# A change to a kernel

A Trainium2 kernel in raw Bass. Each change is traced through the code before it is run; then its result is given, and at the end why.

## The inputs

From the reference program:

~~~python
D_MODEL = 1024
BATCH = 1
SEQ = 256
DEPTH = 2
HEAD_DIM = 64
GROUP_W = D_MODEL // 4
MIX_W = 4 * GROUP_W
DIFF_HEADS = GROUP_W // HEAD_DIM
DIFF_QK_DIM = HEAD_DIM // 2
CONV_W = GROUP_W
CONV_KERNEL = 31
GMLP_HEADS = GROUP_W // HEAD_DIM
GMLP_W = GROUP_W
CHUNK = 128
FOX_HEADS = GROUP_W // HEAD_DIM
FOX_W = GROUP_W
D_FF = ((8 * D_MODEL // 3 + 127) // 128) * 128
Q_BLOCK = 128
N_MOD = 9
EPS = 1e-6
NEG_INF = -1e30
DIFF_Q0 = 0
DIFF_K0 = DIFF_Q0 + DIFF_HEADS * 2 * DIFF_QK_DIM
DIFF_V0 = DIFF_K0 + DIFF_HEADS * 2 * DIFF_QK_DIM
CONV0 = DIFF_V0 + DIFF_HEADS * HEAD_DIM
GMLP0 = CONV0 + 2 * CONV_W
FOX_Q0 = GMLP0 + 2 * GMLP_W
FOX_K0 = FOX_Q0 + FOX_W
FOX_V0 = FOX_K0 + FOX_W
FOX_F0 = FOX_V0 + FOX_W
IN_COLS = FOX_F0 + FOX_HEADS
DIL_GROUPS = ((128, 1), (512, 4), (2048, 16))
HEADS_PER_DIL_GROUP = 4
N_HEADS_A = HEADS_PER_DIL_GROUP * len(DIL_GROUPS)
N_HEADS_B = 6
N_HEADS_C = 6
N_HEADS = N_HEADS_A + N_HEADS_B + N_HEADS_C
MIX_WIDTH = N_HEADS * HEAD_DIM
def setup_inputs(seed=0):
    out = dict(first_inputs(seed))
    for name, value in second_inputs(seed + 1).items():
        if name != "x":
            out[name + "_2"] = value
    return out
def setup_inputs(seed=0):
    import zlib
    import numpy as np
    out = dict(_drawn_inputs(seed))
    spreads = {}
    factors = {'diff_qk_g': 7.763,
     'diff_out_g': 5.028,
     'conv_b': 7.022,
     'conv_norm_g': 5.49,
     'conv_norm_b': 8.0,
     'gmlp_norm_g': 8.0,
     'gmlp_norm_b': 8.0,
     'gmlp_bs': 3.074,
     'fox_qk_g': 8.0}
    for name, (base, spread) in spreads.items():
        noise = np.random.default_rng([zlib.crc32(name.encode()), seed]).standard_normal(out[name].shape)
        drawn = base * np.exp(spread * noise) if base else spread * noise
        out[name] = jnp.asarray(drawn.astype(out[name].dtype))
    for name, factor in factors.items():
        out[name] = (out[name] * factor).astype(out[name].dtype)
    return out
~~~

## The kernel

This version passes the check below. Parts that the changes do not touch are left out, as marked.

~~~python
from contextlib import ExitStack
import math
import numpy as np
import concourse.bass as bass
from concourse import mybir
F32 = mybir.dt.float32
F32R = mybir.dt.float32r
ALU = mybir.AluOpType
ACT = mybir.ActivationFunctionType
AX = mybir.AxisListType
P = 128
D = 1024
S = 256
L = 2
KT = D // P
# ... lines 16 to 40 left out
    at, parts = {}, []
    def put(name, a):
        at[name] = sum(p.shape[1] for p in parts)
# ... lines 44 to 58 left out
        for half in (0, 8):
# ... lines 60 to 72 left out
    before = (k < q).astype(np.float32)
    before = np.concatenate([before[:P, :], before[P:, P:]], axis=1)
# ... lines 75 to 94 left out
        self.part, self.layer, self.count = "pre", None, {}
    def layers(self, block):
        for layer in range(L):
# ... lines 98 to 100 left out
        self.layer = None
# ... lines 102 to 108 left out
    def step(self, mark=None, sem=None, by=1):
        s = sem or self.own
        self.count[s.name] = self.count.get(s.name, 0) + by
        if mark:
            self.plan.marks[self.part, mark] = (s.name, self.part, self.count[s.name])
        return by
# ... lines 115 to 120 left out
    def at(self, mark=None):
        if mark is None:
            return self._value(self.own.name, self.part, self.count.get(self.own.name, 0))
        if not self.old.marks:
            return 1
        for part in PARTS[PARTS.index(self.part)::-1]:
            if (part, mark) in self.old.marks:
                return self._value(*self.old.marks[part, mark])
        raise KeyError(mark)
    def _chunks(self, phase, n, one, two):
        layer = self.layer or 0
# ... lines 132 to 134 left out
    def freed(self, phase, i, before=False):
# ... lines 136 to 152 left out
FF_PARTS = ((0, 6), (6, 6), (12, 5), (17, 5))
DN_PARTS = ((0, 8), (8, 8), (16, 8), (24, 8))
# ... lines 155 to 174 left out
        layer, c = layer - 1, c + ADA_CHUNKS
# ... lines 176 to 181 left out
Z_UNITS = (("ca", (0, 1), 768, False), ("cg", (2, 3), 1024, False), ("dq", (4,), 0, False), ("dk", (5,), 256, False),
# ... lines 183 to 193 left out
AFTER_F2, AFTER_DN = ("f1", "z2 0"), ("z2 1", "final")
# ... lines 195 to 198 left out
def k_tiles(phase, i):
    if phase in ("f1out", "f2out"):
        return FF_PARTS[i % 4]
    if phase == "dn":
        return DN_PARTS[i % 4]
    if phase[0] == "z" and i < 4:
        return 4 * (i % 2), 4
    return 0, 8
# ... lines 207 to 209 left out
def out_bank(g, c):
    return 2 - 2 * (g % 2) + c
class Head:
    def __init__(self, name, kind, maps, out_tile, half):
        self.name, self.kind, self.maps, self.out_tile, self.half = name, kind, maps, out_tile, half
# ... lines 215 to 228 left out
def place_heads(heads):
    n = {"two banks": 0, "four banks": 0, "stick banks": 0, "tp": 0, "pb": 0, "ps": 0}
    banks = {"two banks": (2, 3), "four banks": (2, 3, 0, 1), "stick banks": (2, 3, 4, 5), "pb": (4, 5)}
    last = {}
# ... lines 233 to 237 left out
        before = last.get((kind, i))
        last[kind, i] = frees
# ... lines 240 to 260 left out
def build(nc, dram, out, at, old):
    plan = Plan()
    with ExitStack() as ctx:
# ... lines 264 to 267 left out
        bank = ctx.enter_context(nc.psum_tensor("bank", [P, 8, 512], F32))
        ring = sb("ring", RING, 8, 256)
        w_hi, w_lo = sb("w_hi", 2, 8, 256, dtype=F32R), sb("w_lo", 2, 8, 256, dtype=F32R)
# ... lines 271 to 278 left out
        der = sb("der", 64)
# ... lines 280 to 344 left out
        vector_done, pool_done = sem("vector_done"), sem("pool_done")
# ... lines 346 to 368 left out
        def _(sp):
# ... lines 370 to 375 left out
            def ada_fill(layer, c):
                n = ada_sums(layer, c)
                if (layer, c) == (0, ADA_FIRST + 1):
                    sp.wait_ge(tensor_done, eng.at("first ada 1"))
# ... lines 380 to 447 left out
            def ffn(s, w_in, w_out, layer):
                for p in range(PAIRS):
                    if s == "f1" and layer == 0 and p > 0:
                        next(params, None)
                    for r in range(2):
# ... lines 453 to 455 left out
                        if s == "f1" and layer == 0 and (p, r) == (1, 1):
                            sp.wait_ge(tensor_done, eng.at("first ada row 3"))
# ... lines 458 to 461 left out
                for i in range(16):
# ... lines 463 to 465 left out
                    k0, nk = FF_PARTS[i % 4]
                    fill(s + "out", i, nk, chunk(w_out, layer, k0, nk, 256 * (i // 4)))
            for layer in eng.layers("one"):
                ffn("f1", dram["ffn1_w_in"], dram["ffn1_w_out"], layer)
                for _, chunks, col, _ in Z_UNITS:
                    for j, i in enumerate(chunks):
                        nk = 8 // len(chunks)
                        fill("z", i, nk, chunk(dram["w_in"], layer, nk * j, nk, col))
# ... lines 474 to 476 left out
            for layer in eng.layers("two"):
                for _, chunks, col, _ in Z2_UNITS:
                    for j, i in enumerate(chunks):
                        nk = 8 // len(chunks)
                        fill("z2", i, nk, chunk(dram["w_in_2"], layer, nk * j, nk, col))
# ... lines 482 to 488 left out
                for i in range(16):
                    k0, nk = DN_PARTS[i % 4]
                    fill("dn", i, nk, chunk(dram["w_down_2"], layer, k0, nk, 256 * (i // 4)))
# ... lines 492 to 498 left out
        def _(pool):
            eng = Engine(pool, pool_done, plan, old)
            def split(phase, i):
                r, q = slot_of(phase, i), split_slot(phase, i)
                for half, done in enumerate((weights_split, weights_free[r])):
                    k0, n = halves(phase, i)[half]
                    ks = slice(half * 4, half * 4 + n)
                    pool.wait_ge(weights_rounded, eng.split_chunk(phase, i) * 2 + half + 1)
                    pool.tensor_tensor(w_lo[:, q, ks], ring[:, r, k0:k0 + n], w_hi[:, q, ks], ALU.subtract) \
                        .then_inc(done, 1)
# ... lines 509 to 512 left out
            for layer in eng.layers("two"):
                for phase in ("z2", "up", "dn"):
# ... lines 515 to 518 left out
        def _(pe):
            eng = Engine(pe, tensor_done, plan, old)
            mm = pe.matmul
# ... lines 522 to 529 left out
            def terms(out, w, w_lo, x, x_lo, token_major, start, stop):
                for i, (a, b) in enumerate(((w, x), (w, x_lo), (w_lo, x))):
                    if token_major:
                        a, b = b, a
                    last = mm(out, a, b, start=start and i == 0, stop=stop and i == 2)
                return last
# ... lines 536 to 540 left out
            def product(phase, chunks, outs, token_major=False, free=(), first=None, part=(0, 1)):
                for by, mark in free:
# ... lines 543 to 546 left out
                for i in chunks:
                    q = split_slot(phase, i)
                    for half, (k0, n) in enumerate(halves(phase, i)):
# ... lines 550 to 552 left out
                        for k in range(n if first else 0):
                            kx, kw = k_tiles(phase, i)[0] + k0 + k, half * 4 + k
                            pe.wait_ge(scalar_done, eng.at(f"hi {first} {kx}"))
                            for c in range(2):
                                ws = cols(c)[0]
                                mm(outs[c], w_hi[:, q, kw, ws], hn[:, kx], start=kx == 0 and c == 0, stop=False)
                                mm(outs[c], w_lo[:, q, kw, ws], hn[:, kx], start=False, stop=False)
                            pe.wait_ge(vector_done, eng.at(f"split {first} {kx}"))
                            for c in range(2):
                                last = mm(outs[c], w_hi[:, q, kw, cols(c)[0]], hn_lo[:, kx],
                                          start=False, stop=kx == KT - 1 and c == 1)
                        for c, k in [] if first else [(c, k) for c in range(2) for k in range(n)]:
                            ws, xs = cols(c)
                            kx, kw = k_tiles(phase, i)[0] + k0 + k, half * 4 + k
                            last = terms(outs[c], w_hi[:, q, kw, ws], w_lo[:, q, kw, ws], hn[:, kx, xs],
# ... lines 568 to 574 stand in the diff
                    if last_x and i == chunks[-1]:
                        pe.wait_ge(parts_done, eng.at(last_x))
                    for half, (k0, n) in enumerate(halves(phase, i)):
                        half_ready(phase, i, half)
                        for c in range(2):
                            if i == chunks[0] and half == 0:
# ... lines 581 to 590 stand in the diff
                            elif half and i == chunks[-1]:
                                last.then_inc(tensor_done, eng.step(done))
            def plain_product(phase, i, x, outs, done, ks=(), free=(), ready={}, begun=()):
                s = slot_of(phase, i)
                ks = ks or [k for k in range(KT) if k not in begun]
                ends = len(ks) + len(begun) == KT
                for c in range(2):
                    for by, mark in free[c:c + 1]:
                        pe.wait_ge(by, eng.at(mark))
                    if c == 0:
                        pe.wait_ge(weights_in[s], eng.arrived(phase, i))
                    for j, k in enumerate(ks):
                        if c == 0 and k in ready:
                            pe.wait_ge(vector_done, eng.at(ready[k]))
                        last = mm(outs[c], ring[:, s, k, c * P:(c + 1) * P], x[:, k, :],
                                  start=not begun and j == 0, stop=ends and j == len(ks) - 1)
                    if ends and c == 1:
                        last.then_inc(weights_free[s], 1)
                    elif ends:
                        last.then_inc(tensor_done, eng.step(done))
            def norm_sum(n):
                pe.wait_ge(vector_done, eng.at(f"added {n} 5"))
                mm(norm_total, ones, square_sum[:], start=True, stop=False)
                for k in (6, 7):
                    pe.wait_ge(scalar_done, eng.at(f"square {n} {k}"))
                    last = mm(norm_total, ones, square[:, k % 2], start=False, stop=(k == 7))
                last.then_inc(tensor_done, eng.step(f"sum {n}"))
            def ada_reduce(layer, c):
                n, col = ada_sums(layer, c), ada_column(c)
                pe.wait_ge(ada_summed, n + 1)
                for j in range(4):
                    js = slice(j * P, (j + 1) * P)
                    last = mm(bank[:, 7, col + j:col + j + 1], ada_acc[:, n % 2, js], ones[:, 0:1], start=True, stop=True)
                last.then_inc(ada_reduced, 1)
            def ada_fold(layer, batch):
# ... lines 626 to 632 left out
                for q in range(4):
                    last = mm(bank[:, 7, 4 * c:4 * (c + n)], tab("fold", P, 96 - 32 * q), sums[:, q],
# ... lines 635 to 644 left out
            for k in range(KT):
                last = mm(norm_total, ones, x_squares[:, k], start=(k == 0), stop=(k == KT - 1))
            last.then_inc(tensor_done, eng.step("sum f1"))
            def ada_product(c, parts):
                k = 0
                for i, nk in parts:
                    pe.wait_ge(first_ada_in[i], 16)
                    for j in range(nk):
                        last = mm(bank[0:1, 1, :], cond[:, k:k + 1], first_ada[i][:, j], start=(k == 0), stop=(k == KT - 1))
                        k += 1
                last.then_inc(tensor_done, eng.step(f"first ada row {c}"))
            def ada_turn(c):
                pe.wait_ge(scalar_done, eng.at(f"ada row {c}"))
                col = ada_column(c)
                for j in range(4):
                    last = mm(bank[:, 7, col + j:col + j + 1], ada_row[:, c // 2, j * P:(j + 1) * P], ones[0:1, 0:1],
                              start=True, stop=True)
                last.then_inc(tensor_done, eng.step(f"first ada {c}"))
# ... lines 663 to 668 left out
            for l in range(L):
                for j in range(4):
                    turn(bank[:, 6 * l, j * P:(j + 1) * P], rows_ws[:, l, j], f"ws turned {l}" if j == 3 else None)
            ada_turn(1)
            ada_reduce(0, 0)
            ada_product(3, ((3, 4), (4, 4)))
            ada_reduce(0, 2)
            ada_turn(3)
            def ffn(s, layer, following):
                for p in range(PAIRS):
                    for r in range(2):
                        b = bank[:, 2 * (p % 2) + r].rearrange("p (c s) -> p c s", c=2)
                        free = ((silu_done, f"{s} hi {p - 2}") if r else (parts_done, f"{s} gated {p - 2}"),)
                        product(s + "in", (2 * p + r,), (b[:, 0], b[:, 1]), first=s if p == r == 0 else None,
                                free=free if p >= 2 else ())
                    if (s, p) in (("f1", 9), ("f2", 8)):
# ... lines 685 to 691 stand in the diff
            def stick_scores(b, q, k):
                mm(b[:, 0:256], k[:, 0:P], q, start=True, stop=False, skip_group_check=True)
                mm(b[:, 256:384], k[:, P:S], q[:, P:S], start=False, stop=False, skip_group_check=True)
                for c0 in (0, 256):
                    last = mm(b[:, c0:c0 + P], ident_r[:], unseen[:], start=False, stop=c0 > 0, skip_group_check=True)
                return last
            def scores(hd, q, k, maps=(0, 1)):
                for m, (qi, ki, _, _) in enumerate(hd.maps):
                    if m not in maps:
                        continue
                    sbk, free = hd.sb[m]
                    if free:
                        pe.wait_ge(done_by(free), eng.at(free))
# ... lines 705 to 707 left out
                    else:
                        fox = hd.kind == "fox"
                        for c0, c1, n in ((0, P, P), (P, SCW, S)):
                            qq = slice(0, P) if c0 == 0 else slice(P, S)
                            last = mm(b[:, c0:c1], q[:, qi, qq], k[:, ki, 0:n], start=True, stop=not fox)
                            if fox:
                                last = mm(b[:, c0:c1], fa[:, qi, qq], fb[:, 0:n], start=False, stop=True)
                    last.then_inc(tensor_done, eng.step(f"scores {hd.name} {m}"))
            def turned(hd, q, k, tile):
                if hd.kind == "stick":
                    b, sp_ = bank[:, hd.sb[0][0]], tile[:, hd.tp[1][0], :]
                    pe.wait_ge(vector_done, eng.at(f"sp {hd.name}"))
                    mm(b[:, 0:256], tab("neg_suffix"), sp_[:, 0:256], start=False, stop=False, skip_group_check=True)
                    mm(b[:, 128:256], tab("neg_ones"), sp_[:, 256:384], start=False, stop=False, skip_group_check=True)
                    mm(b[:, 256:384], tab("neg_suffix"), sp_[:, 256:384], start=False, stop=True, skip_group_check=True) \
# ... lines 723 to 725 left out
                for m in range(len(hd.pb)):
                    pb, free = hd.pb[m]
                    if free:
                        pe.wait_ge(scalar_done, eng.at(free))
# ... lines 730 to 732 left out
            def outputs(hd, v, tt, evacuated):
# ... lines 734 to 737 left out
                for m in range(n):
                    pe.wait_ge(scalar_done, eng.at(f"copied {hd.name} {m}"))
                    vt = hd.maps[m][2]
                    p_ = tt[:, hd.ps[m][0]]
                    mm(b[:, 0:S], v[:, 0, vt * P:(vt + 1) * P], p_[:, 0:S], start=(m == 0), stop=False)
                    last = mm(b[:, P:S], v[:, 1, vt * P:(vt + 1) * P], p_[:, S:SCW], start=False, stop=(m == n - 1))
                last.then_inc(tensor_done, eng.step(f"out {hd.name}"))
            def attention(heads, q_of, tile, tt, filler):
                for i in range(len(heads) + STEPS_AFTER):
# ... lines 747 to 755 left out
                    for j, hd in enumerate(heads):
                        if j + lag(heads, j) + 1 == i:
                            outputs(hd, q_of(hd)[2], tt,
                                    f"heads {heads[0].name} {hd.pair - 2}" if hd.pair >= 2 else None)
            for layer in eng.layers("one"):
# ... lines 761 to 771 left out
                def z_unit(i):
                    name, chunks, _, tm = Z_UNITS[i]
                    b = bank[:, i % 4].rearrange("p (c s) -> p c s", c=2)
                    product("z", chunks, (b[:, 0], b[:, 1]), token_major=tm,
                            first="z" if i == 0 else None,
                            free=(z_free[name],) if name in z_free else ())
                def group_sum(name, group, b):
                    pe.wait_ge(scalar_done, eng.at(f"{name} squares"))
                    mm(bank[:, b], tab(group), qs[:, 0 if name in ("dq", "fq", "od") else 1, :],
# ... lines 781 to 794 left out
                for k in range(KT):
                    last = terms(bank[:, 4, 0:S], wf_hi[:, k], wf_lo[:, k], hn[:, k], hn_lo[:, k], False,
# ... lines 797 to 802 left out
                for j in range(4):
                    for c in range(2):
                        last = mm(bank[:, j // 2].rearrange("p (a c s) -> p a c s", a=2, c=2)[:, j % 2, c],
# ... lines 806 to 811 left out
                def between(i, rest):
# ... lines 813 to 816 left out
                    if i == 5:
                        pe.wait_ge(vector_done, eng.at("max d3 1"))
                        for j in range(2):
                            last = mm(bank[:, 0, 0:S], ones, cv[:, j, :], start=(j == 0), stop=(j == 1))
                        last.then_inc(tensor_done, eng.step("conv mean"))
                    if i == 6:
                        pe.wait_ge(scalar_done, eng.at("conv squares"))
                        for j in range(2):
                            last = mm(bank[:, 1, 0:S], ones, cg[:, j, :], start=(j == 0), stop=(j == 1))
# ... lines 826 to 829 left out
                    if i == 10:
                        pe.wait_ge(scalar_done, eng.at("od rstd"))
                        pe.wait_ge(scalar_done, eng.at("conv done"))
# ... lines 833 to 835 left out
                for i in range(4):
                    plain_product("o", i, mix, (bank[:, 2 * (i % 2), 0:S], bank[:, 2 * (i % 2) + 1, 0:S]), f"o {i}",
                                  begun=() if i else MIX_EARLY,
                                  ready={} if i else {0: "od normed", 6: "heads d0 2", 7: "heads d0 3"},
                                  free=((vector_done, f"h f2 {2 * i - 4}"), (vector_done, f"h f2 {2 * i - 3}"))
# ... lines 841 to 843 left out
            for layer in eng.layers("two"):
# ... lines 845 to 848 left out
                def z2_unit(p, part=(0, 1)):
                    _, chunks, _, tm = Z2_UNITS[p]
                    b = (bank[:, p % 4] if p < BEFORE_HEADS else bank[:, p % 2]).rearrange("p (c s) -> p c s", c=2)
                    before = p - (4 if p <= BEFORE_HEADS else 2)
                    product("z2", chunks, (b[:, 0], b[:, 1]), token_major=tm, part=part,
                            free=(freed_by(before),) if before >= 0 and 0 in part else (),
                            first=f"z2 {layer}" if p == 0 else None)
# ... lines 856 to 870 left out
                for i in range(4):
# ... lines 872 to 877 left out
                    for br, (_, k0, nk) in enumerate(y_parts):
# ... lines 879 to 881 left out
                        for c in range(2):
                            for k in range(nk):
                                last = mm(b[:, c], ring[:, s, k0 + k, c * P:(c + 1) * P], o2[:, k0 + k, :],
# ... lines 885 to 887 left out
                    last.then_inc(weights_free[s], 1)
                for i in range(4):
                    plain_product("wo", i, merged, (bank[:, 2 * (i % 2), 0:S], bank[:, 2 * (i % 2) + 1, 0:S]),
                                  f"wo {i}", ready={} if i else {0: "merged 2", 6: "merged 3"}, free=((vector_done, f"h up {2 * i - 4}"),
                                                   (vector_done, f"h up {2 * i - 3}")) if i >= 2 else ())
                for i in range(16):
                    b = bank[:, i % 4].rearrange("p (c s) -> p c s", c=2)
                    product("up", (i,), (b[:, 0], b[:, 1]), first=None if i else "up",
                            free=((parts_done, f"up split {i - 4}"),) if i >= 4
                            else () if i else ((vector_done, "h up 4"),))
                    if i == 0:
# ... lines 899 to 905 stand in the diff
            def token_sum(squares, stop):
                for t in range(2):
                    last = mm(bank[:, 4, t:t + 1], squares[:, t * P:(t + 1) * P], ones[:, 0:1],
                              start=squares is first_six and t == 0, stop=stop and t == 1, skip_group_check=True)
                return last
            first_six = square_sum
            pe.wait_ge(vector_done, eng.at("added final 5"))
            token_sum(first_six, False)
            for t in range(2):
                if t:
                    pe.wait_ge(vector_done, eng.at("h final 7"))
# ... lines 917 to 928 left out
        def _(act):
# ... lines 930 to 947 left out
            def round_half(phase, i, half):
                r, q = slot_of(phase, i), split_slot(phase, i)
                k0, n = halves(phase, i)[half]
                act.wait_ge(weights_used, eng.split_chunk(phase, i) * 2 + half + 1)
                f(w_hi[:, q, half * 4:half * 4 + n], ring[:, r, k0:k0 + n], ACT.Copy).then_inc(weights_rounded, 1)
# ... lines 953 to 1008 left out
            def ffn(s, following):
# ... lines 1010 to 1025 left out
                for i in range(2, 16):
                    round_chunk(s + "out", i)
                    if i in (5, 9, 13):
                        take_squares(following, (i // 2 - 2, i // 2 - 1))
# ... lines 1030 to 1086 left out
            def copy_row(c):
                act.wait_ge(tensor_done, eng.at(f"first ada row {c}"))
# ... lines 1089 to 1094 left out
            for layer in eng.layers("one"):
# ... lines 1096 to 1149 left out
                def between(i):
# ... lines 1151 to 1163 left out
                    if i == 8:
# ... lines 1165 to 1167 left out
                        for j in range(2):
                            f(mix[:, 2 + j, :], cd[:, j, :], ACT.Silu,
                              bias=par[:, R_CONV_NB + j:R_CONV_NB + j + 1],
                              scale=par[:, R_CONV_G + j:R_CONV_G + j + 1]) \
                                .then_inc(scalar_done, eng.step("conv done" if j else None))
# ... lines 1173 to 1181 left out
            for layer in eng.layers("two"):
                squares_and_norm(f"z2 {layer}", "z2")
                ahead[0] = 2
                def copy_out(p):
                    i, chunks, _, _ = Z2_UNITS[p]
                    act.wait_ge(weights_used, eng.at(f"used z2 {chunks[-1]}"))
# ... lines 1188 to 1263 left out
        def _(dve):
            eng = Engine(dve, vector_done, plan, old)
            tt, ts, stt = dve.tensor_tensor, dve.tensor_scalar, dve.scalar_tensor_tensor
            def col(t, i):
                return t[:, i:i + 1]
            def partial_sum(n, src, part, dst):
                nk = KT
                ts(part, src[:, 0], col(cond, 0), None, ALU.mult).then_inc(vector_done, eng.step())
                for k in range(1, nk - 1):
                    dve.wait_ge(vector_done, eng.at())
                    stt(part, src[:, k], col(cond, k), part, ALU.mult, ALU.add).then_inc(vector_done, eng.step())
                dve.wait_ge(vector_done, eng.at())
                stt(dst, src[:, nk - 1], col(cond, nk - 1), part, ALU.mult, ALU.add).then_inc(ada_summed, 1)
            def ada_sum(layer, c):
# ... lines 1278 to 1286 left out
                dve.tensor_reduce(ada_columns[:, 16 * place:16 * (place + 1)],
                                  turned_.rearrange("p (b r) -> p b r", r=32), AX.X, ALU.add) \
                    .then_inc(vector_done, eng.step(f"ada columns {place + ADA_FIRST}"))
            def modulation(layer, first, last, summed):
                if summed == (0, 3):
                    dve.wait_ge(ada_reduced, 2)
                    dve.wait_ge(tensor_done, eng.at("first ada 3"))
                else:
                    dve.wait_ge(ada_reduced, ada_batch(*summed)[1])
                at_ = MOD_TILES if first == 0 else first
                tt(mod[:, first:last], bank[:, 7, at_:at_ + last - first], par_all[:, layer, first:last], ALU.add) \
                    .then_inc(vector_done, eng.step())
                dve.wait_ge(vector_done, eng.at())
            def add_squares(n, g):
                for k in (2 * g, 2 * g + 1):
                    dve.wait_ge(vector_done, eng.at())
                    dve.wait_ge(scalar_done, eng.at(f"square {n} {k}"))
                    if k:
                        tt(norm_rstd if k < 5 else square_sum[:], square[:, k % 2], norm_rstd, ALU.add) \
# ... lines 1306 to 1316 left out
            for l in range(L):
                dve.wait_ge(tensor_done, eng.at(f"ws turned {l}"))
                tt(par_all[:, l, O_WST:O_WST + 512].rearrange("p (h t) -> p h t", h=4),
# ... lines 1320 to 1325 left out
            def scale_norm(n, gains, shift=None):
                dve.wait_ge(vector_done, eng.at())
                dve.wait_ge(scalar_done, eng.at(f"rstd {n}"))
                for k in range(KT + 1):
                    if k < KT:
                        if k >= 2:
                            dve.wait_ge(vector_done, eng.at())
                        stt(normed[:, k % 2], h[:, k, :], gains(k), norm_rstd,
                            ALU.mult, ALU.mult) \
                            .then_inc(vector_done, eng.step(f"normed k {n} {k}"))
                    if k:
                        dve.wait_ge(scalar_done, eng.at(f"hi {n} {k - 1}"))
                        if shift is None:
                            i = tt(hn_lo[:, k - 1, :], normed[:, (k - 1) % 2], hn[:, k - 1, :], ALU.subtract)
                        else:
                            i = stt(hn_lo[:, k - 1, :], normed[:, (k - 1) % 2], col(mod, shift + k - 1),
                                    hn[:, k - 1, :], ALU.add, ALU.subtract)
                        i.then_inc(vector_done, eng.step(f"split {n} {k - 1}"))
            def gated_scale(dst, scale_at, gain_at):
                return stt(der[:, dst:dst + 8], mod[:, scale_at:scale_at + 8], 1.0,
                           par[:, gain_at:gain_at + 8], ALU.add, ALU.mult)
            def ffn(s, gate_at, layer, following):
                for p in range(PAIRS):
# ... lines 1349 to 1356 left out
                    tt(bank[:, 2 * j], act_tmp[:, j], bank[:, 2 * j + 1], ALU.mult) \
                        .then_inc(vector_done, eng.step(f"{s} mult {p}"))
                    dve.wait_ge(silu_done, eng.at(f"{s} hi {p}"))
                    tt(gated[:, 2 * p:2 * p + 2, 1, :], bank[:, 2 * j].rearrange("p (c s) -> p c s", c=2),
                       gated[:, 2 * p:2 * p + 2, 0, :], ALU.subtract).then_inc(parts_done, eng.step(f"{s} gated {p}", parts_done))
                if s == "f1":
                    modulation(layer, 16, 48, (layer, 11))
                ts(der[:, 24:32], mod[:, gate_at:gate_at + 8], 0.5, None, ALU.mult) \
                    .then_inc(vector_done, eng.step())
                dve.wait_ge(vector_done, eng.at())
                for g in range(4):
                    of = ada_chunk(s + "out", g, layer)
                    if of:
                        ada_sum(*of)
                    if g:
                        add_squares(following, g - 1)
                    for c in range(2):
                        k = 2 * g + c
                        if c == 0:
# ... lines 1376 to 1383 stand in the diff
                    t, sp_ = tile[:, hd.tp[0][0]], tile[:, hd.tp[1][0]]
                    if hd.tp[1][1]:
                        dve.wait_ge(tensor_done, eng.at(hd.tp[1][1]))
                    dve.wait_ge(scalar_done, eng.at(f"ln {hd.name}"))
                    stt(sp_, bank[:, hd.sb[0][0], 0:SCW], 0.0, t, ALU.max, ALU.add) \
                        .then_inc(vector_done, eng.step(f"sp {hd.name}"))
                    return
                for m, (_, _, _, mask) in enumerate(hd.maps):
                    if m not in maps:
                        continue
                    dve.wait_ge(tensor_done, eng.at(f"scores {hd.name} {m}"))
                    dve.sem_inc(passed[1], 1)
                    for j, (c0, c1) in enumerate(((0, P), (P, SCW))):
                        dve.tensor_tensor_reduce(
                            out=tile[:, hd.tp[m][0], c0:c1], in0=bank[:, hd.sb[m][0], c0:c1],
                            in1=tab(mask, c1 - c0, c0), scale=1.0, scalar=-3e38, op0=ALU.add, op1=ALU.max,
# ... lines 1400 to 1406 left out
                elif len(hd.maps) == 1:
# ... lines 1408 to 1412 left out
            def scaling(hd, tile):
# ... lines 1414 to 1418 left out
                if n == 3:
                    dve.tensor_reduce(st[:, 8:10], st[:, 10:16].rearrange("p (m j) -> p j m", j=2),
                                      AX.X, ALU.add).then_inc(vector_done, eng.step())
# ... lines 1422 to 1425 left out
                if hd.kind == "diff":
                    ts(st[:, 12:14], st[:, 12:14], small[:, 4:5], None, ALU.mult).then_inc(vector_done, eng.step())
                    dve.wait_ge(vector_done, eng.at())
                    for j, (c0, c1) in enumerate(((0, P), (P, SCW))):
# ... lines 1430 to 1432 left out
                        stt(a, b, st[:, 12 + j:13 + j], a, ALU.mult, ALU.add) \
# ... lines 1434 to 1450 left out
            def conv_taps(n):
                for j in range(tap[0], min(tap[0] + n, CONV_K)):
                    if j:
                        dve.wait_ge(vector_done, eng.at())
                    for i in range(2):
                        w = col(par, O_CW + 2 * j + i)
                        src = yp[:, i, j:j + S]
                        part = bank[:, 7, i * S:(i + 1) * S]
                        if j == 0:
                            ins = ts(part, src, w, col(par, R_CONV_B + i), ALU.mult, ALU.add)
                        else:
                            ins = stt(cv[:, i, :] if j == CONV_K - 1 else part, src, w, part, ALU.mult, ALU.add)
# ... lines 1463 to 1478 left out
            for layer in eng.layers("one"):
# ... lines 1480 to 1484 left out
                scale_norm("f1", lambda k: col(der, k), 0)
# ... lines 1486 to 1491 left out
                ts(der[:, 32:36], tab("in32", 4), col(par, R_DQ), None, ALU.mult).then_inc(vector_done, eng.step())
                ts(der[:, 36:38], tab("in64_eighth", 2), col(par, R_FQ), None, ALU.mult) \
                    .then_inc(vector_done, eng.step())
                ts(der[:, 38:39], col(par, R_DO), lam_init[:, 1:2], None, ALU.mult).then_inc(vector_done, eng.step())
                tt(small[:, 40:44], tab("in32", 4), par[:, O_FB:O_FB + 4], ALU.mult) \
                    .then_inc(vector_done, eng.step())
                dve.wait_ge(vector_done, eng.at())
                dve.tensor_reduce(small[:, 8:9], small[:, 40:44], AX.X, ALU.add).then_inc(vector_done, eng.step())
                lam = par[:, O_LAM:O_LAM + 128].rearrange("p (a b c) -> p a b c", a=2, b=2)
                tt(ft[:, 2, 0:64].rearrange("p (a c) -> p a c", a=2), lam[:, :, 0], lam[:, :, 1], ALU.mult) \
                    .then_inc(vector_done, eng.step())
                dve.wait_ge(vector_done, eng.at())
                dve.tensor_reduce(small[:, 0:2], ft[:, 2, 0:64].rearrange("p (a c) -> p a c", a=2), AX.X, ALU.add) \
                    .then_inc(vector_done, eng.step("lambda sums"))
                scale_norm("z", lambda k: col(der, 8 + k), 24)
# ... lines 1507 to 1511 left out
                tt(wf_parts[:, 1], forget, wf_parts[:, 0], ALU.subtract).then_inc(vector_done, eng.step())
# ... lines 1513 to 1542 left out
                tt(small[:, 4:5], small[:, 3:4], small[:, 2:3], ALU.subtract).then_inc(vector_done, eng.step())
                dve.wait_ge(vector_done, eng.at())
                tt(small[:, 4:5], small[:, 4:5], lam_init[:, 0:1], ALU.subtract).then_inc(vector_done, eng.step())
# ... lines 1546 to 1550 left out
                tt(ft[:, 1, :], ft[:, 1, :], ft[:, 0, :], ALU.subtract).then_inc(vector_done, eng.step())
                dve.wait_ge(vector_done, eng.at())
                dve.tensor_tensor_scan(ft[:, 2, :], ones[:, 0:1].to_broadcast([P, S]), ft[:, 1, :], 0.0,
                                         ALU.mult, ALU.add).then_inc(vector_done, eng.step())
# ... lines 1555 to 1579 left out
                for j in range(4):
# ... lines 1581 to 1585 left out
                    tt(dst, b, bias.to_broadcast([64, 2, P]), ALU.add).then_inc(vector_done, eng.step())
                    dve.wait_ge(vector_done, eng.at())
                    tt(dst, dst, u_[r, j // 2, :].rearrange("p (c t) -> p c t", c=2), ALU.mult) \
                        .then_inc(vector_done, eng.step("mixed out" if j == 3 else None))
                def between(i):
                    if i == 5:
                        dve.wait_ge(tensor_done, eng.at("conv mean"))
                        for j in range(2):
                            stt(cd[:, j, :], bank[:, 0, 0:S], -1.0 / 256, cv[:, j, :], ALU.mult, ALU.add) \
                                .then_inc(vector_done, eng.step("conv centred" if j else None))
                    if i == 7:
                        dve.wait_ge(scalar_done, eng.at("conv rstd"))
                        for j in range(2):
                            tt(cd[:, j, :], cd[:, j, :], rstd[:], ALU.mult) \
                                .then_inc(vector_done, eng.step("conv normed" if j else None))
                    if i == 9:
                        dve.wait_ge(scalar_done, eng.at("od rstd"))
                        for j in range(2):
                            stt(mix[:, j, :], od[:, j, :], col(der, 38), rr[:, 0, j * S:(j + 1) * S],
# ... lines 1605 to 1608 left out
                for i in range(4):
                    if i:
                        add_squares("f2", i - 1)
                    for c in range(2):
# ... lines 1613 to 1617 left out
                        stt(h[:, k, :], bank[:, 2 * (i % 2) + c, 0:S], col(mod, 40 + k), h[:, k, :],
                            ALU.mult, ALU.add).then_inc(vector_done, eng.step(f"h f2 {k}"))
                dve.wait_ge(vector_done, eng.at())
                scale_norm("f2", lambda k: col(der, 16 + k), 48)
                ffn("f2", 64, layer, AFTER_F2[layer])
            for layer in eng.layers("two"):
# ... lines 1624 to 1627 left out
                scale_norm(f"z2 {layer}", lambda k: col(norm2, 8 * layer + k))
                cosb = tab("cos", S).rearrange("p (o s) -> p o s", o=1).to_broadcast([P, 2, S])
                sinb = tab("sin", S).rearrange("p (o s) -> p o s", o=1).to_broadcast([P, 2, S])
                for n, i in enumerate(ROTARY):
# ... lines 1632 to 1638 left out
                    tt(by_cos[:, 0:t], src[:, 0:t], cosb[:, 0:t], ALU.mult) \
                        .then_inc(vector_done, eng.step(None if half else f"by cos {i}"))
                    dve.wait_ge(vector_done, eng.at())
                    tt(rot[:, 0:t], rot[:, 0:t], sinb[:, 0:t], ALU.mult).then_inc(vector_done, eng.step())
                    dve.wait_ge(vector_done, eng.at())
                    if i < 6:
                        dst = q2[:, 4 * i:4 * i + 4, :].rearrange("p (t a) s -> p t a s", a=2)
                        tt(rot[:, 0:t], rot[:, 0:t], by_cos[:, 0:t], ALU.add).then_inc(vector_done, eng.step())
# ... lines 1647 to 1653 left out
                    else:
                        k0 = 2 * (i - 6)
                        if half:
                            dve.tensor_copy(k2[:, k0 + 1, :], src[:, 1]).then_inc(vector_done, eng.step(f"by cos {i}"))
                        tt(k2[:, k0:k0 + t, :], rot[:, 0:t], by_cos[:, 0:t], ALU.add) \
# ... lines 1659 to 1661 left out
                for i in range(4):
# ... lines 1663 to 1666 left out
                    for br in range(3):
# ... lines 1668 to 1671 left out
                        tt(t if br else dst, b, g, ALU.mult).then_inc(vector_done, eng.step())
                        dve.wait_ge(vector_done, eng.at())
                        if br:
                            tt(dst, dst, t, ALU.add) \
                                .then_inc(vector_done, eng.step(f"merged {i}" if br == 2 else None))
                            dve.wait_ge(vector_done, eng.at())
                for i in range(4):
                    if i:
                        add_squares("up", i - 1)
                    for c in range(2):
# ... lines 1682 to 1686 left out
                        tt(h[:, k, :], bank[:, 2 * (i % 2) + c, 0:S], h[:, k, :], ALU.add) \
                            .then_inc(vector_done, eng.step(f"h up {k}"))
                    for k in (2 * i, 2 * i + 1):
                        dve.wait_ge(scalar_done, eng.at(f"hi up {k}"))
                        tt(hn_lo[:, k, :], normed[:, k % 2], hn[:, k, :], ALU.subtract) \
                            .then_inc(vector_done, eng.step(f"split up {k}"))
                rstd_2 = rstd.rearrange("p (o s) -> p o s", o=1).to_broadcast([P, 2, S])
                for i in range(16):
# ... lines 1695 to 1697 left out
                    both = bank[:, i % 4].rearrange("p (c s) -> p c s", c=2)
                    tt(both, both, rstd_2, ALU.mult).then_inc(vector_done, eng.step())
                    dve.wait_ge(vector_done, eng.at())
                    tt(bank[:, i % 4], act_tmp[:, i % 2], bank[:, i % 4], ALU.mult) \
                        .then_inc(vector_done, eng.step(f"up squared {i}"))
                    dve.wait_ge(relu_done, eng.at(f"up hi {i}"))
                    two = slice(2 * i, 2 * i + 2)
                    tt(up2[:, two, 1, :], bank[:, i % 4].rearrange("p (c s) -> p c s", c=2), up2[:, two, 0, :],
                       ALU.subtract).then_inc(parts_done, eng.step(f"up split {i}", parts_done))
                for g in range(4):
                    if g:
                        add_squares(AFTER_DN[layer], g - 1)
                    for c in range(2):
                        k = 2 * g + c
                        if c == 0:
# ... lines 1713 to 1720 stand in the diff
                                .then_inc(vector_done, eng.step(f"weighted {k}"))
            eng._close()
    return plan
def kernel(**inputs):
    import concourse.bacc as bacc
    from concourse.bass_utils import run_bass_kernel_spmd
    table, at = constant_tables()
    arrays = {name: np.ascontiguousarray(inputs[name]) for name in IN_NAMES}
    arrays["constants"] = table
    def program(old):
        nc = bacc.Bacc("TRN2", target_bir_lowering=False, num_devices=1)
# ... lines 1732 to 1739 left out
~~~

## The check

Each version is built for the chip and then run in the instruction-level simulator with its race detector on. The run must end, and the outputs must be finite and agree with the reference within bounds. A version can fail by a data race, a semaphore race, a deadlock, NaN or inf, wrong values, a read of memory that it has not written, or a refusal by the build. The simulator fills memory that was never written with NaN and refuses most reads of bytes that still belong to an earlier tile. The race detector takes semaphore waits and drains, with what follows from them, as order. Queue order serves between TensorE's matmuls and transposes, except in the row-tile case below; on another engine it does not order a compute instruction's write after an earlier compute instruction's read, whatever the distance. It also counts as data races, when nothing orders them, two engines on one PSUM bank and 32-partition quadrant, reads included; two matmuls from different row tiles of one tiling mode into one bank and quadrant; and two Pool instructions in which different Q7 cores both read or both write the same 16 partitions, the cores being counted from each operand's start partition. A wait on an engine's compute instruction covers its earlier compute instructions. Most reads of SBUF or PSUM bytes last written under another tensor's name are refused, padding included.

## Change 1, to the kernel above

~~~diff
--- before.py
+++ after.py
@@ -568,7 +568,7 @@
                                          hn_lo[:, kx, xs], token_major, kx == 0 and c == 0, kx == KT - 1 and c == 1)
                         last.then_inc(weights_used, eng.step(f"used {phase} {i}" if half else
                                                              f"half used {phase} {i}", weights_used))
-            def out_product(phase, chunks, x, outs, done, free, last_x):
+            def out_product(phase, chunks, x, banks, done, free, last_x):
                 total = sum(k_tiles(phase, i)[1] for i in chunks)
                 for i in chunks:
                     q = split_slot(phase, i)
@@ -581,10 +581,13 @@
                                 for by, mark in free[c:c + 1]:
                                     pe.wait_ge(by, eng.at(mark))
                             ws = slice(c * P, (c + 1) * P)
+                            both, first = bank[:, banks[c]], bank[:, banks[c], 0:S]
+                            kx, kw = k_tiles(phase, i)[0] + k0, half * 4
                             for k in range(n):
-                                kx, kw = k_tiles(phase, i)[0] + k0 + k, half * 4 + k
-                                last = terms(outs[c], w_hi[:, q, kw, ws], w_lo[:, q, kw, ws], x[:, kx, 0], x[:, kx, 1],
-                                             False, kx == 0, kx == total - 1)
+                                mm(both, w_hi[:, q, kw + k, ws], x[:, kx + k].rearrange("p a s -> p (a s)"),
+                                   start=kx + k == 0, stop=False, skip_group_check=True)
+                                last = mm(first, w_lo[:, q, kw + k, ws], x[:, kx + k, 0], start=False,
+                                          stop=kx + k == total - 1, skip_group_check=True)
                             if c == 1:
                                 last.then_inc(weights_used, eng.step(f"used {phase} {i}" if half else
                                                                      f"half used {phase} {i}", weights_used))
@@ -685,7 +688,7 @@
                         ada_fold(layer, 0 if s == "f1" else 2)
                 for g in range(4):
                     out_product(s + "out", tuple(range(4 * g, 4 * g + 4)), gated,
-                                (bank[:, out_bank(g, 0), 0:S], bank[:, out_bank(g, 1), 0:S]), f"{s} out {g}",
+                                (out_bank(g, 0), out_bank(g, 1)), f"{s} out {g}",
                                 ((vector_done, f"h {following} {2 * g - 4}"), (vector_done, f"h {following} {2 * g - 3}"))
                                 if g >= 2 else ((parts_done, f"{s} gated {PAIRS - 2}"),) if g == 0 else (),
                                 f"{s} gated {PAIRS - 1}" if g == 0 else None)
@@ -899,7 +902,7 @@
                         norm_sum("up")
                 for g in range(4):
                     out_product("dn", tuple(range(4 * g, 4 * g + 4)), up2,
-                                (bank[:, 2 * (g % 2), 0:S], bank[:, 2 * (g % 2) + 1, 0:S]), f"dn out {g}",
+                                (2 * (g % 2), 2 * (g % 2) + 1), f"dn out {g}",
                                 ((vector_done, f"h {AFTER_DN[layer]} {2 * g - 4}"), (vector_done, f"h {AFTER_DN[layer]} {2 * g - 3}"))
                                 if g >= 2 else ((parts_done, "up split 13"),) if g == 0 else (),
                                 "up split 15" if g == 0 else None)
@@ -1376,8 +1379,11 @@
                             dve.wait_ge(tensor_done, eng.at(f"{s} out {g}"))
                         else:
                             dve.wait_ge(weights_used, eng.at(f"used {s}out {4 * g + 3}"))
-                        stt(h[:, k], bank[:, out_bank(g, c), 0:S], col(der, 24 + k), h[:, k], ALU.mult, ALU.add) \
-                            .then_inc(vector_done, eng.step(f"h {following} {k}"))
+                        for a in range(2):
+                            stt(h[:, k], bank[:, out_bank(g, c), a * S:(a + 1) * S], col(der, 24 + k), h[:, k],
+                                ALU.mult, ALU.add).then_inc(vector_done, eng.step(f"h {following} {k}" if a else None))
+                            if a == 0:
+                                dve.wait_ge(vector_done, eng.at())
             def maxima(hd, tile, maps=(0, 1, 2)):
                 st = stat[:, hd.u % 4]
                 if hd.kind == "stick":
@@ -1713,8 +1719,11 @@
                             dve.wait_ge(tensor_done, eng.at(f"dn out {g}"))
                         else:
                             dve.wait_ge(weights_used, eng.at(f"used dn {4 * g + 3}"))
-                        tt(h[:, k], bank[:, 2 * (g % 2) + c, 0:S], h[:, k], ALU.add) \
-                            .then_inc(vector_done, eng.step(f"h {AFTER_DN[layer]} {k}"))
+                        for a in range(2):
+                            tt(h[:, k], bank[:, 2 * (g % 2) + c, a * S:(a + 1) * S], h[:, k], ALU.add) \
+                                .then_inc(vector_done, eng.step(f"h {AFTER_DN[layer]} {k}" if a else None))
+                            if a == 0:
+                                dve.wait_ge(vector_done, eng.at())
                         if layer + 1 == L:
                             dve.wait_ge(vector_done, eng.at())
                             ts(result[:, k], h[:, k], col(norm2, 32 + k), None, ALU.mult) \
~~~

### Trace

**1. Hunks in diff order.**
- `out_product` signature: `outs` (two 256-column views) becomes `banks` (two bank numbers).
- Inner loop: three 256-column matmuls per k tile become one 512-column matmul of `w_hi` against x's hi and lo parts, plus one 256-column matmul of `w_lo` against the hi part. `start`, `stop` and `skip_group_check` change.
- The ffn call passes `out_bank(g, c)`, and the dn call passes `2 * (g % 2) + c`: banks 0 to 3.
- DVE in ffn: two `stt` per k, over columns 0:256 and 256:512. The first takes an unmarked `vector_done` step and is followed by a wait.
- DVE in dn: the same with `tt`.

**2. Are the new operands legal?** `gated[:, 2 * p:2 * p + 2, 1, :]` fixes the layout as [P, tile, part, S], and `up2` is written the same way. `x[:, kx + k]` is therefore [P, 2, 256]. Its rearrangement `"p a s -> p (a s)"` is contiguous, 512 elements, hi first. The stationary slice `w_hi[:, q, kw + k, ws]` has 128 columns. The output `bank[:, banks[c]]` is [P, 512] F32, 2048 bytes. The Trainium skill's TensorE page puts the moving maximum at 512 for all dtypes, with at most 512 fp32 outputs in one PSUM bank. Both limits are met exactly.

**3. Indices by hand.** `halves` is left out, but the old code used `k_tiles(phase, i)[0] + k0 + k` and `half * 4 + k`, and the new code has the same sums with k moved.
- ffn, i=0 of the group: base 0, first kx 0, so `start` is true once per bank.
- Middle chunk i=2: base 12, kx 12 to 16, neither flag set.
- Last chunk i=3: base 17, kx up to 21. `total` = 6+6+5+5 = 22, so `stop` is true at 21.
- dn: total 32, last kx 31.

`first` and `both` are rebuilt for each c. The name `first` has no other use in the printed body of `out_product`.

**4. Is the accumulation right?** For kx=0, the `both` matmul has start true: it clears the bank's bits and writes w_hi·x_hi in 0:256 and w_hi·x_lo in 256:512, setting the bits of all 512 columns. The next matmul, into `first` with start false, adds w_lo·x_hi to 0:256. At kx=1, `both` adds to both halves. The c=1 bank gets its own start because `start` depends on kx alone and the bank differs. No second start lands in an open bank. The final halves sum to the same three products as before, and the halves are later summed.

**5. The upper half never sees `stop=True`; does that matter?** The last `both` matmul has stop false, and only `first` stops. By the skill's PSUM page, `last_mm` has no observable effect. The group check is skipped on every matmul of this group. The running stick path has the same shape: `stick_scores` starts 0:256, the matmuls there never stop, the stop falls on 256:384, and the DVE reads `bank[:, hd.sb[0][0], 0:SCW]`. Such a bank is reused later by `plain_product("wo", ...)` (banks 2 and 3 are in "stick banks"), with the check on and start true. Neither a read of unstopped columns nor a later checked start has a visible obstacle.

**6. Are x's two parts ready?** The `both` matmul reads hi and lo together at each tile. In ffn g=0, the first wait is `gated 9` on `parts_done`, covering tiles up to 19. Tiles 20 and 21 lie in chunk 3, before which the code runs `pe.wait_ge(parts_done, eng.at(last_x))` for `gated 10`. The subtraction that signals `gated p` itself waits for `silu_done` `hi p`, so hi is covered. In dn, split 13 covers tiles to 27, chunks 0 to 2 use tiles 0 to 23, and chunk 3 waits for split 15. Later groups follow in PE order. Closed.

**7. Are whole banks free, now that 256:512 is written?**
- ffn g=0 uses banks 2 and 3. Pair 9 held banks 2 and 3, and `gated 9` follows the multiply that read bank 3 and is itself the last read of bank 2.
- g=1 uses banks 0 and 1, held by pair 10. `gated 10` was waited in g=0.
- g=2 waits for `h ... 0` and `h ... 1`, which read banks 2 and 3; g=3 waits for h 2 and h 3, banks 0 and 1.
- dn g=0 uses banks 0 and 1: up 12 and 13 were there, and split 13 covers both. g=1 uses banks 2 and 3, covered by split 15.

The `h` mark now sits on the a=1 instruction (`if a else None`), so it covers both reads of the bank.

**8. Could another tensor live in the upper halves of banks 0 to 3?** The definitions of `norm_rstd` and `norm_total` are left out. DVE runs `add_squares(following, 0)` on `norm_rstd` after the g=0 updates, while PE writes group 1 and, once h 0 and h 1 are done, group 2, with nothing ordering those. A home in any of banks 0 to 3 would already be a bank conflict in the passing version, because that rule counts the bank, not columns. For `norm_total`, `norm_sum("up")` is followed by up chunk 1 into bank 1 with no free wait, against a reader of the sum on another engine; bank 0 is likewise written by chunk 4 on only a split-0 wait, and split 0 needs that norm. The ada columns are in bank 7 and the token sums in bank 4. No printed accessor uses a half of banks 0 to 3 across these groups.

**9. Do the DVE reads wait for both halves?** For c=0, DVE waits for `{s} out {g}`, whose increment is on `last`, the final c=0 `first` matmul. Matmuls complete in program order, so the final `both` matmul is done. For c=1 it waits for `used {s}out {4g+3}`, attached to c=1's last matmul. When DVE reads bank c=0, PE writes bank c=1, a different bank. PE returns to the first bank only in group g+2, behind the h marks.

**10. The in-place double update of h.** For k=0: a=0 writes `h[:, 0]` and increments, `dve.wait_ge(vector_done, eng.at())` waits for that count, then a=1 reads `h[:, 0]` and writes it. The read-after-write is ordered, as the skill's VectorE page requires. For k=1 the target is another slice. The next consumers are behind the marked h waits. In dn the final `result[:, k]` multiply keeps its wait after the a loop, now waiting on the a=1 count. Each instruction has a single PSUM tensor input, with `h` the other.

**11. Semaphore counts and deadlock.** Each k adds one `vector_done` increment, counted by `eng.step`, and marks are looked up by name through `old`; the affected waits name `h ... k` or use `eng.at()`. The own-count wait is on an instruction already issued, so no cycle appears. The unseen `_value` computes the numbers and cannot be checked here, but no literal vector count is printed. TensorE step positions are unchanged: `out` on c=0, `used` on c=1.

**12. Phase changes.** After ffn group 3, the next product's first matmul into banks 0 onward waits for `hi ...`, which needs the norm over all of h, so h 7's a=1 read is done. ACT's readers of h take the same marks and therefore see the second update.

**13. Weighing.** No fault follows from the printed lines. The riskiest access is the new DVE read of columns 256:512 with the next full-bank write behind it; the mark `f"h {following} {k}" if a else None` closes it, together with the PE wait on that mark. What remains is the unstopped upper half, supported by the stick path's identical shape, and the hidden definitions. The forecast is that the version runs correctly.

Verdict before the run: it passes the check (chance of passing: 91 in 100).

### Result

The version passed the check. It also gave the right result on a Trainium2 chip.

## Why change 1 passed

A near version failed with a data race:

~~~text
PsumBankConflict: PSUM bank conflict (core 0): DVE READ(bank) and the earlier PE WRITE(bank) both use PSUM bank 2, partitions 0-31, and nothing orders them: the earlier instruction is PE instruction #1214 and engine DVE is only synchronized with PE instructions through #1212.
Prior Instruction I-3754 :  PE Matmult out=[dt.float32@bank_set+1024:[[4096, 128], [1, 256]]] in=[dt.float32r@gated_52_set+10752:[[11264, 128], [1, 256]], dt.float32r@w_lo_set+3328:[[4096, 128], [1, 128]]] start_tensor_calc=False stop_tensor_calc=True tile_size=(128, 128) tile_position=(0, 0)  update:S[tensor_done]++1
[cut]
~~~

From that version to this one:

~~~diff
--- before.py
+++ after.py
@@ -577,5 +577,4 @@
                     for half, (k0, n) in enumerate(halves(phase, i)):
                         half_ready(phase, i, half)
-                        ends = half and i == chunks[-1]
                         for c in range(2):
                             if i == chunks[0] and half == 0:
@@ -585,20 +584,13 @@
                             both, first = bank[:, banks[c]], bank[:, banks[c], 0:S]
                             kx, kw = k_tiles(phase, i)[0] + k0, half * 4
-                            order = [(k, low) for k in range(n) for low in range(2)]
-                            if ends:
-                                order.sort(key=lambda o: o[1])
-                            for k, low in order:
-                                if low:
-                                    last = mm(first, w_lo[:, q, kw + k, ws], x[:, kx + k, 0], start=False,
-                                              stop=kx + k == total - 1, skip_group_check=True)
-                                else:
-                                    last = mm(both, w_hi[:, q, kw + k, ws], x[:, kx + k].rearrange("p a s -> p (a s)"),
-                                              start=kx + k == 0, stop=False, skip_group_check=True)
-                                if ends and (k, low) == (n - 1, 0):
-                                    last.then_inc(tensor_done, eng.step(f"{done} low {c}"))
+                            for k in range(n):
+                                mm(both, w_hi[:, q, kw + k, ws], x[:, kx + k].rearrange("p a s -> p (a s)"),
+                                   start=kx + k == 0, stop=False, skip_group_check=True)
+                                last = mm(first, w_lo[:, q, kw + k, ws], x[:, kx + k, 0], start=False,
+                                          stop=kx + k == total - 1, skip_group_check=True)
                             if c == 1:
                                 last.then_inc(weights_used, eng.step(f"used {phase} {i}" if half else
                                                                      f"half used {phase} {i}", weights_used))
-                            elif ends:
+                            elif half and i == chunks[-1]:
                                 last.then_inc(tensor_done, eng.step(done))
             def plain_product(phase, i, x, outs, done, ks=(), free=(), ready={}, begun=()):
@@ -1384,14 +1376,13 @@
                     for c in range(2):
                         k = 2 * g + c
-                        dve.wait_ge(tensor_done, eng.at(f"{s} out {g} low {c}"))
-                        stt(h[:, k], bank[:, out_bank(g, c), S:2 * S], col(der, 24 + k), h[:, k], ALU.mult, ALU.add) \
-                            .then_inc(vector_done, eng.step())
-                        dve.wait_ge(vector_done, eng.at())
                         if c == 0:
                             dve.wait_ge(tensor_done, eng.at(f"{s} out {g}"))
                         else:
                             dve.wait_ge(weights_used, eng.at(f"used {s}out {4 * g + 3}"))
-                        stt(h[:, k], bank[:, out_bank(g, c), 0:S], col(der, 24 + k), h[:, k], ALU.mult, ALU.add) \
-                            .then_inc(vector_done, eng.step(f"h {following} {k}"))
+                        for a in range(2):
+                            stt(h[:, k], bank[:, out_bank(g, c), a * S:(a + 1) * S], col(der, 24 + k), h[:, k],
+                                ALU.mult, ALU.add).then_inc(vector_done, eng.step(f"h {following} {k}" if a else None))
+                            if a == 0:
+                                dve.wait_ge(vector_done, eng.at())
             def maxima(hd, tile, maps=(0, 1, 2)):
                 st = stat[:, hd.u % 4]
@@ -1725,14 +1716,13 @@
                     for c in range(2):
                         k = 2 * g + c
-                        dve.wait_ge(tensor_done, eng.at(f"dn out {g} low {c}"))
-                        tt(h[:, k], bank[:, 2 * (g % 2) + c, S:2 * S], h[:, k], ALU.add) \
-                            .then_inc(vector_done, eng.step())
-                        dve.wait_ge(vector_done, eng.at())
                         if c == 0:
                             dve.wait_ge(tensor_done, eng.at(f"dn out {g}"))
                         else:
                             dve.wait_ge(weights_used, eng.at(f"used dn {4 * g + 3}"))
-                        tt(h[:, k], bank[:, 2 * (g % 2) + c, 0:S], h[:, k], ALU.add) \
-                            .then_inc(vector_done, eng.step(f"h {AFTER_DN[layer]} {k}"))
+                        for a in range(2):
+                            tt(h[:, k], bank[:, 2 * (g % 2) + c, a * S:(a + 1) * S], h[:, k], ALU.add) \
+                                .then_inc(vector_done, eng.step(f"h {AFTER_DN[layer]} {k}" if a else None))
+                            if a == 0:
+                                dve.wait_ge(vector_done, eng.at())
                         if layer + 1 == L:
                             dve.wait_ge(vector_done, eng.at())
~~~

The easiest place to break is the DVE read of columns 256:512. Those columns finish their sums one matmul before columns 0:256, yet both halves share one PSUM bank. The protection is that both reads (`for a in range(2)`) stand after `dve.wait_ge(tensor_done, eng.at(f"{s} out {g}"))`, or after the `used` wait for c=1. Those increments sit on `last`, the final `w_lo` matmul into that bank.

The near version instead sorted the `w_hi` matmuls first in the last half and signalled `low {c}` on the last of them. It let DVE read `S:2 * S` while `w_lo` matmuls still wrote 0:256.

The message fits. Bank offset 1024 is bank 2, which is `out_bank(0, 0)`. The gated offset 10752 is 21 × 512, so tile 21, hi part. The matmul has stop true and `tensor_done` ++1, so it is the last c=0 matmul. DVE is synchronized only through #1212, two instructions before #1214. With n = 2 in that half, the two later ones are the `w_lo` matmuls. The DVE instruction is likely the early `stt`, since the message does not name it.

The deciding rule, from the check, the message and the PSUM page, is that order is needed per bank and quadrant, not per column.

The trace in hindsight. The forecast was right. Step 9 decided it: `{s} out {g}` is on the final c=0 `first` matmul, so the whole bank is finished before either read, and PE is then in another bank. Steps 7 and 10 close bank reuse and the repeated update of `h`.

One argument in step 8 does not hold. Up split 0 needs the norm, so chunk 4's write to bank 0 comes after the read of `norm_total` and shows no conflict there. What rules out bank 0 is that `norm_sum("up")` runs after chunk 0 has filled all of bank 0, and DVE still needs that product. Rechecked: 22 and 32 tiles, `gated 9` to tile 19, split 13 to tile 27, and the bank assignments.

The pass settles the doubts of step 5 (the upper half never stopped) and step 8 (unseen homes of `norm_total` and `norm_rstd`). Step 8 rested partly on inference about left-out definitions, step 3 on the left-out `halves`, and step 11 on the left-out `_value`. The chip run gave the right result for this version; the near version has no chip run shown.

To carry over. When one accumulation is widened over a whole PSUM bank and its parts finish at different matmuls, check that every other engine's read is ordered against every matmul into that bank, for instance by waiting for the last one, even if the columns it reads were complete earlier.
